# A change to a kernel

A Trainium2 kernel in raw Bass. Each change is traced through the code before it is run; then its result is given, and at the end why.

## The inputs

From the reference program:

~~~python
D_MODEL = 1024
BATCH = 1
SEQ = 1024
DEPTH = 2
DEC_BATCH = 8
DEC_SEQ = 1
PAST_LEN = 8192
PAGE_SIZE = 128
CONV_W = 4
D_RG = D_MODEL
RG_HEADS = 8
RG_BW = D_RG // RG_HEADS
RG_C = 8.0
D_ML = D_MODEL
ML_HEADS = 4
ML_DH = D_ML // ML_HEADS
D_RET = D_MODEL
RET_HEADS = 4
RET_DH = D_RET // RET_HEADS
N_BRANCH = 3
CHUNK = 128
ROPE_BASE = 10000.0
EPS = 1e-6
IN_SPLITS = (D_RG, D_RG, D_ML, D_ML, D_RET, D_RET, D_RET, D_RET, N_BRANCH * D_MODEL)
D_IN = 2 * D_RG + 2 * D_ML + 4 * D_RET + N_BRANCH * D_MODEL
kernel_name = 'hybrid_rglru_mlstm_retention_step'
~~~

The reference program's inputs, by name, type and shape:

~~~text
x_prompt: float32 [1, 1024, 1024]
x_sample: float32 [8, 1, 1024]
c_prompt: float32 [1, 1024]
c_sample: float32 [8, 1024]
state_rg_h: float32 [2, 8, 1024]
state_rg_conv: float32 [2, 8, 3, 1024]
state_ml_C: float32 [2, 8, 4, 256, 256]
state_ml_n: float32 [2, 8, 4, 256]
state_ml_m: float32 [2, 8, 4]
state_ml_conv: float32 [2, 8, 3, 1024]
state_ret_S: float32 [2, 8, 4, 256, 256]
w_ada: float32 [2, 1024, 3072]
b_ada: float32 [2, 3072]
norm_pre: float32 [2, 1024]
norm_post: float32 [2, 1024]
w_in: float32 [2, 1024, 11264]
rg_conv_w: float32 [2, 4, 1024]
rg_conv_b: float32 [2, 1024]
rg_w_a: float32 [2, 8, 128, 128]
rg_b_a: float32 [2, 1024]
rg_w_x: float32 [2, 8, 128, 128]
rg_b_x: float32 [2, 1024]
rg_lambda: float32 [2, 1024]
ml_conv_w: float32 [2, 4, 1024]
ml_conv_b: float32 [2, 1024]
ml_w_q: float32 [2, 4, 256, 256]
ml_w_k: float32 [2, 4, 256, 256]
ml_w_v: float32 [2, 4, 256, 256]
ml_w_if: float32 [2, 3072, 8]
ml_b_if: float32 [2, 8]
ml_skip: float32 [2, 1024]
ml_gn: float32 [2, 1024]
ret_gn: float32 [2, 1024]
w_out: float32 [2, 1024, 1024]
~~~

## The kernel

This version passes the check below. Parts that the changes do not touch are left out, as marked.

~~~python
from contextlib import ExitStack
import numpy as np
import concourse.bass as bass
from concourse import mybir
F32 = mybir.dt.float32
F32R = mybir.dt.float32r
ACT = mybir.ActivationFunctionType
ALU = mybir.AluOpType
P = 128
DEPTH, D, SEQ, NB = 2, 1024, 1024, 8
T = SEQ + NB
KT = D // P
NG, GW = 3, T // 3
HEADS, DH, CONV = 4, 256, 4
CH, NC = 128, SEQ // 128
EPS = 1e-6
RG_C = 8.0
PAST = 8192
NADA, NIN, NOUT = 3 * KT, 11 * KT, KT
NT = NIN + NOUT
XML0, RG0, RET0, ML0, OUT0 = 0, 8, 32, 72, 88
HCOL = 36
LOG1P_TERMS = [1.0 / n for n in (15, 13, 11, 9, 7, 5, 3)]
PAR = {}
# ... lines 25 to 30 left out
NPAR = _o
CR, CD = 8, 64
DMA_CREDIT = ("xsp0", "xsp1", "cs_st0", "cs_st1", "st_out")
N_PROJ = 3 * (NIN + NOUT)
def weight_order():
    xrg, zrg, xml, zml, q, k, v, g, ga, gb, gc = (range(8 * i, 8 * i + 8) for i in range(11))
    order = list(xml)
    for j in range(8):
        order += [xrg[j], zrg[j], ga[j]]
    for h in range(4):
        a, b = 2 * h, 2 * h + 1
        order += [q[a], q[b], k[a], k[b], v[a], v[b], g[a], gc[a], g[b], gc[b]]
    for h in range(4):
        a, b = 2 * h, 2 * h + 1
        order += [zml[a], gb[a], zml[b], gb[b]]
    return order
def build(nc, io):
    with ExitStack() as ctx:
        def sb(name, shape, dt=F32):
            return ctx.enter_context(nc.sbuf_tensor(name, shape, dt))
        def sem(name):
            return ctx.enter_context(nc.semaphore(name))
        ident = sb("ident", [P, P])
        ones = sb("ones", [P, P])
        mask = sb("mask", [P, P])
        dret = sb("dret", [P, 4, P])
# ... lines 57 to 87 left out
        nmrow = sb("nmrow", [4, SEQ])
        selh = sb("selh", [4, P])
# ... lines 90 to 93 left out
        sm = sb("sm", [P, 64])
# ... lines 95 to 97 left out
        W_SIZE = 15720
        work = sb("work", [P, W_SIZE])
        def wv(off, n):
            assert off + n <= W_SIZE
            return work[:, off:off + n]
        wada = [wv(o, KT * P) for o in (0, T, 7 * T, 8 * T, 9 * T)] + [wraw[0][:, :]]
        NWA = len(wada)
# ... lines 105 to 121 left out
        vt = wv(4 * T, 2 * T).rearrange("p (a t) -> p a t", a=2)
# ... lines 123 to 125 left out
        xc2 = wv(9 * T, 2 * T).rearrange("p (a t) -> p a t", a=2)
        dm = wv(11 * T, SEQ)
        B0 = 12 * T
        st = wv(B0, 514).rearrange("p (a e) -> p a e", a=2)
        wvv = wv(B0 + 514, 512).rearrange("p (i e) -> p i e", i=2)
# ... lines 131 to 134 left out
        sd = [wv(B1 + 1540 + 128 * i, 128) for i in range(2)]
        inter = wv(B1 + 1796, 257)
        hn = wv(B1 + 2053, 257)
        wqk = wv(B1, 1024).rearrange("p (m i j) -> p m i j", m=2, i=2)
        rtmp = [wv(B1 + T * i, T) for i in range(2)]
        psum = ctx.enter_context(nc.psum_tensor("psum", [P, 8, 512], F32))
        TK, ST, PN1, PN2, PS = 3, 4, 5, 6, 7
        own = {
            "pe": "mm ada_mm sq_used ab_mm gp_done tr_mm bc_mm rg_mm kv_mm st_mm num_mm ps_mm ht_mm qk_mm dm_mm vs_mm "
                  "vb_mm hs_mm red_mm osq_used",
            "act": "evac ada_out sqr rs_sqrt uH_ready wif_ready ab_out sig_done rows_in row_exp lam_exp "
                   "tr_out exr_exp bc_out rg_sig rg_ev rg_sq2 rg_sqrt kv_out in_done qk_ev vs_out "
                   "dm_exp cs_dec sq_done red_sqrt osq ors_sqrt",
            "dve": "ada_ready rs_var tmp_ready plane_ready zeroed xj_pad conv_done xc_ready row_abs lam_abs "
                   "stk_ready rg_xc rg_fac rg_y rope_done stt vw_done sd_done h_ready var_ready hn_ready ht_done "
                   "fold_zero g_mul br_done selh dm_arg dm_done dg_done cs_new red_in red_out ors_var xnew ldone",
            "pool": "hi_done split",
            "sp": "xsp0 xsp1 cs_st0 cs_st1 st_out sdone",
        }
        S = {n: sem(n) for names in own.values() for n in names.split()}
        for n in "settled ada_in0 ada_in1 ada_in2 ada_in3 ada_in4 ada_in5 const_in x_in par_in wraw0 wraw1 wt_in0 wt_in1 rgw_in0 rgw_in1 rope_in ml_in cs_in0 cs_in1 xt_in0 xt_in1 spill out_st".split():
            S[n] = sem(n)
        def open_balance(eng, who):
            for n in own[who].split():
                eng.sem_inc(S[n], CD if n in DMA_CREDIT else CR)
        def settle(eng):
            eng.sem_inc(S["settled"], 1)
        def pcol(name, i, n=1):
            return par[:, bass.ds(PAR[name][0] + i, n)]
        def tok(ap, g):
            return ap[:, g * GW:(g + 1) * GW]
        def gate_bank(n):
            return n if n < 3 else n % 2
        def evs(l, t, g):
            return l * N_PROJ + 3 * t + g + 1
        def mms(l, t, g):
            return (l * NT + t) * 3 + g + 1
        block = ctx.enter_context(nc.Block())
        def load_state(sp, n8, b):
            sp.wait_ge(S[f"cs_st{b % 2}"], CD + 64 * n8 + 16 * (b // 2))
            settle(sp)
            sp.wait_ge(S["hs_mm"], CR + 8 * n8 + b - 1)
            settle(sp)
            sp.dma_start(cst[b % 2][:, :, :], io["st_in"][n8, :, b]).then_inc(S[f"cs_in{b % 2}"], 16)
        @block.sync
        def _(sp):
# ... lines 181 to 188 left out
            with sp.Fori(0, DEPTH) as l:
# ... lines 190 to 205 left out
                with sp.Fori(0, KT // 2) as i:
                    for s in range(2):
# ... lines 208 to 210 left out
                        sp.wait_ge(S["xc_ready"], CR + KT * l + j + 1)
                        sp.dma_start(io["xc_d"][j], yj[s]).then_inc(S[f"xsp{s}"], 16)
                with sp.Fori(0, KT // 2) as i:
                    for s in range(2):
# ... lines 215 to 218 left out
                settle(sp)
                sp.dma_start(io["p_m"][l], mc[:, NC:NC + 1]).then_inc(S["out_st"], 16)
                sp.dma_start(io["s_m"][l], smx[:, 1, :]).then_inc(S["out_st"], 16)
                sp.dma_start(io["s_mconv"][l], mcsn[:, :, :, :]).then_inc(S["out_st"], 16)
                sp.dma_start(rope[:, :, :], io["rope"]).then_inc(S["rope_in"], 16)
                sp.dma_start(io["rg_h"][l], rhn[:, :, :]).then_inc(S["out_st"], 16)
                sp.dma_start(io["s_rconv"][l], rcsn[:, :, :, :]).then_inc(S["out_st"], 16)
                sp.dma_start(io["p_conv"][l], pcn[:, :, :, :]).then_inc(S["out_st"], 16)
                for ml in (False, True):
                    with sp.Fori(0, HEADS) as h:
                        n8 = 8 * l + 4 * ml + h
                        for b in range(2):
                            load_state(sp, n8, b)
                        if ml:
                            sp.wait_ge(S["br_done"], CR + n8)
                            sp.wait_ge(S["xsp0"], CD + 128 * (l + 1))
                            sp.wait_ge(S["xsp1"], CD + 128 * (l + 1))
                            settle(sp)
                            for a in range(2):
                                sp.dma_start(vt[:, a, :], io["xml_d"][2 * h + a]).then_inc(S["ml_in"], 16)
                                sp.dma_start(xc2[:, a, :], io["xc_d"][2 * h + a]).then_inc(S["ml_in"], 16)
                            sp.dma_start(wqk.rearrange("p m i j -> p (m i j)"), io["wqk"][l, h]).then_inc(S["ml_in"], 16)
                            sp.dma_start(wvv.rearrange("p i e -> p (i e)"), io["wv"][l, h]).then_inc(S["ml_in"], 16)
                        for b in range(NB):
                            sp.wait_ge(S["cs_new"], CR + 8 * n8 + b + 1)
                            settle(sp)
                            sp.dma_start(io["s_st"][n8, :, b], cst[b % 2][:, :, :]).then_inc(S[f"cs_st{b % 2}"], 16)
                            if b + 2 < NB:
                                load_state(sp, n8, b + 2)
# ... lines 248 to 253 left out
                        else:
                            sp.sem_inc(S["st_out"], 32)
                sp.wait_ge(S["out_st"], 96 * (l + 1))
                sp.wait_ge(S["st_out"], CD + 48 * 8 * (l + 1))
                for s in range(2):
                    sp.wait_ge(S[f"cs_st{s}"], CD + 64 * 8 * (l + 1))
                sp.sem_inc(S["sdone"], 1)
            sp.wait_ge(S["ldone"], CR + DEPTH)
            for k in range(KT):
                sp.dma_start(io["y"][k], xm[:, k, :]).then_inc(S["x_in"], 16)
            sp.wait_ge(S["x_in"], 48 * KT)
        @block.gpsimd
        def _(pool):
# ... lines 267 to 276 left out
                    pool.tensor_tensor(wL[s][:, :, :], raw, wH[s][:, :, :].bitcast(F32), ALU.subtract).then_inc(S["split"], 1)
# ... lines 278 to 298 left out
        def _(pe):
            open_balance(pe, "pe")
            def proj_group(l, t, s, g, hi=uH, lo=uL, bank=None, lag=3):
                if g == 0:
                    pe.wait_ge(S["split"], CR + l * NT + t + 1)
                pe.wait_ge(S["evac"], CR + evs(l, t, g) - lag)
                for k in range(KT):
                    for n, (w, x) in enumerate(((wH, hi), (wL, hi), (wH, lo))):
                        mm = pe.matmul(psum[:, g if bank is None else bank, 0:GW], w[s][:, k, :], x[:, k, g * GW:(g + 1) * GW],
                                       start=(k == 0 and n == 0), stop=(k == KT - 1 and n == 2))
                mm.then_inc(S["mm"], 1)
            def proj(l, t, s, lag=3):
                for g in range(NG):
                    proj_group(l, t, s, g, lag=lag)
            def proj_rising(l, t, first):
                pe.wait_ge(S["split"], CR + l * NT + t + 1)
                pe.wait_ge(S["evac"], CR + evs(l, t, 0) - 1)
                for k in range(KT):
                    pe.wait_ge(S["plane_ready"], CR + first + k + 1)
                    for g in range(NG):
                        for n, (w, x) in enumerate(((wH, uH), (wL, uH), (wH, uL))):
                            mm = pe.matmul(psum[:, g, 0:GW], w[0][:, k, :], x[:, k, g * GW:(g + 1) * GW],
                                           start=(k == 0 and n == 0), stop=(k == KT - 1 and n == 2))
                        if k == KT - 1:
                            mm.then_inc(S["mm"], 1)
            def gate_group(l, t0, n):
                proj_group(l, t0 + n // 3, (n // 3) % 2, n % 3, bank=gate_bank(n), lag=3 if n == 2 else 2)
# ... lines 326 to 328 left out
            with pe.Fori(0, DEPTH) as l:
# ... lines 330 to 358 left out
                def gate_sums(n, s):
                    pe.wait_ge(S["xc_ready"], CR + n + 1)
                    for g in range(NG):
                        pe.matmul(psum[0:HCOL, ST + g, 0:GW], fj[s][:, 0, :], tok(yj[s], g), start=False, stop=False,
                                  skip_group_check=True)
                        mm = pe.matmul(psum[0:HCOL, ST + g, 0:GW], fj[s][:, 1, :], xj[s][:, 3 + g * GW:3 + (g + 1) * GW],
                                       start=False, stop=True, skip_group_check=True)
                    mm.then_inc(S["gp_done"], 1)
# ... lines 367 to 406 left out
                def stage_a(n8, c, ml):
                    cs = slice(c * CH, (c + 1) * CH)
                    pe.wait_ge(S["kv_out"], CR + 8 * n8 + c)
                    for a in range(2):
                        pe.transpose(psum[:, TK, a * P:(a + 1) * P], kt[:, a, cs], ident[:, :])
                    for a in range(2):
                        if ml:
                            mm = pe.matmul(psum[:, TK, 256:512], vt[:, a, cs], wvv[:, a, :], start=(a == 0), stop=(a == 1))
                        else:
                            mm = pe.transpose(psum[:, TK, 256 + a * P:256 + (a + 1) * P], vt[:, a, cs], ident[:, :])
                    mm.then_inc(S["kv_mm"], 1)
                    pe.wait_ge(S["sd_done"], CR + 8 * n8 + c)
                    pe.wait_ge(S["ht_done"], CR + 8 * n8 + c - 2)
                    for a in range(2):
                        mm = pe.matmul(psum[:, ST, 0:CH], kt[:, a, cs], qt[:, a, cs], start=(a == 0), stop=(a == 1))
                    mm.then_inc(S["st_mm"], 1)
                def stage_b(n8, c, ml):
                    cs, e = slice(c * CH, (c + 1) * CH), 257 if ml else 256
                    pe.wait_ge(S["vw_done"], CR + 8 * n8 + c + 1)
                    pe.wait_ge(S["sd_done"], CR + 8 * n8 + c + 1)
                    pe.wait_ge(S["h_ready"], CR + 8 * n8 + c)
                    pe.wait_ge(S["in_done"], CR + 8 * n8 + c)
                    pe.wait_ge(S["stt"], CR + 9 * n8 + c + 1)
                    pe.matmul(psum[:, PN1, 0:e], sd[c % 2], vtok[c % 2][:, 0:e], start=True, stop=True)
                    if ml:
                        for a in range(2):
                            pe.matmul(psum[:, PN1, 300 + a:301 + a], ktok[c % 2][:, a * P:(a + 1) * P], vw[c % 2][:, 256:257],
                                      start=True, stop=True)
                    for a in range(2):
                        mm = pe.matmul(psum[:, PN2, 0:e], qt[:, a, cs], st[:, a, 0:e], start=(a == 0), stop=(a == 1))
                    mm.then_inc(S["num_mm"], 1)
                    for a in range(2):
                        mm = pe.matmul(psum[:, PS, 256 * a:256 * a + 256], ktok[c % 2][:, a * P:(a + 1) * P],
                                       vw[c % 2][:, 0:256], start=True, stop=True)
                    mm.then_inc(S["ps_mm"], 1)
                def stage_c(n8, c):
                    pe.wait_ge(S["hn_ready"], CR + 8 * n8 + c + 1)
                    pe.wait_ge(S["sd_done"], CR + 8 * n8 + min(c + 3, NC))
                    pe.wait_ge(S["ht_done"], CR + 8 * n8 + c)
                    for a in range(2):
                        mm = pe.transpose(psum[:, ST, (a + 1) * P:(a + 2) * P], hn[:, a * P:(a + 1) * P], ident[:, :])
                    mm.then_inc(S["ht_mm"], 1)
                def sample_rows(n8, b):
                    pe.wait_ge(S["dg_done"], CR + 8 * n8 + b + 1)
                    pe.matmul(psum[:, 2, 0:DH], ones[:, :], dg[:, :], start=True, stop=True).then_inc(S["vb_mm"], 1)
                def sample_query(n8, b):
                    pe.wait_ge(S["cs_new"], CR + 8 * n8 + b + 1)
                    for a in range(2):
                        o = 256 + a * NB + b
                        for d in range(2):
                            mm = pe.matmul(psum[:, 2, o:o + 1], cst[b % 2][:, d, a * P:(a + 1) * P], qs[:, 0, d, b:b + 1],
                                           start=(d == 0), stop=(d == 1))
                    mm.then_inc(S["hs_mm"], 1)
                def sample_sum(n8, r):
                    pe.wait_ge(S["red_in"], CR + 2 * n8 + 1 + r)
                    for d in range(2):
                        mm = pe.matmul(psum[:, TK, 16 * r:16 * r + 8], ones[:, :], sm2[:, 1 + r, 8 * d:8 * d + 8],
                                       start=(d == 0), stop=(d == 1))
                    mm.then_inc(S["red_mm"], 1)
                def chunks(l, h, n8, t0, ml):
                    for slot in range(NC + 2):
                        if slot < NC:
                            stage_a(n8, slot, ml)
                        if slot <= NC:
                            gate_group(l, t0, slot + 3)
                        if slot >= 2:
                            stage_c(n8, slot - 2)
                        if 1 <= slot <= NC:
                            stage_b(n8, slot - 1, ml)
                            sample_query(n8, slot - 1)
                        if slot == 0 and ml:
                            for d in range(2):
                                mm = pe.matmul(psum[:, 2, 300:308], ones[:, :], sm2[:, 6, 8 * d:8 * d + 8],
                                               start=(d == 0), stop=(d == 1))
                        if slot < NC:
                            sample_rows(n8, slot)
                        if slot >= NC:
                            if slot == NC:
                                pe.wait_ge(S["kv_out"], CR + 8 * n8 + NC)
                            sample_sum(n8, slot - NC)
                settle(pe)
                with pe.Fori(0, HEADS) as h:
                    n8 = 8 * l + h
                    t0 = RET0 + 10 * h
                    for m in range(6):
# ... lines 492 to 495 left out
                    pe.wait_ge(S["evac"], CR + evs(l, t0 + 5, 2))
                    chunks(l, h, n8, t0 + 6, False)
                settle(pe)
                with pe.Fori(0, HEADS) as h:
                    n8 = 8 * l + 4 + h
                    t0 = ML0 + 4 * h
                    pe.wait_ge(S["selh"], CR + 4 * l + h + 1)
                    pe.wait_ge(S["ht_done"], CR + 8 * n8)
                    pe.wait_ge(S["red_out"], CR + n8)
                    for a in range(2):
                        mm = pe.matmul(psum[:, TK + a, 0:512], selh[:, :], nmrow[:, 512 * a:512 * a + 512], start=True, stop=True)
                    mm.then_inc(S["dm_mm"], 1)
                    for n in range(3):
                        gate_group(l, t0, n)
                    pe.wait_ge(S["ml_in"], 96 * (4 * l + h) + 96)
                    pe.wait_ge(S["dm_arg"], CR + 4 * l + h + 1)
                    for n in range(12):
                        m, a, g = n // 6, (n // 3) % 2, n % 3
                        pe.wait_ge(S["qk_ev"], CR + 12 * (4 * l + h) + n - 3)
                        for i in range(2):
                            mm = pe.matmul(psum[:, TK + n % 4, 0:GW], wqk[:, m, i, a * P:(a + 1) * P],
                                           xc2[:, i, g * GW:(g + 1) * GW], start=(i == 0), stop=(i == 1))
                        mm.then_inc(S["qk_mm"], 1)
                    for a in range(2):
                        for i in range(2):
                            mm = pe.matmul(psum[:, PS, a * NB:(a + 1) * NB], wvv[:, i, a * P:(a + 1) * P], vt[:, i, SEQ:T],
                                           start=(i == 0), stop=(i == 1))
                    mm.then_inc(S["vs_mm"], 1)
                    pe.wait_ge(S["qk_ev"], CR + 12 * (4 * l + h) + 12)
                    pe.wait_ge(S["rope_done"], CR + n8 + 1)
                    pe.wait_ge(S["vs_out"], CR + 4 * l + h + 1)
                    chunks(l, h, n8, t0, True)
                for g in range(NG):
                    if g == 0:
                        pe.wait_ge(S["br_done"], CR + 8 * l + 8)
                    pe.matmul(psum[:, ST + g, 0:GW], zf[:, 0:1].to_broadcast([P, P]), ones[:, 0:1].to_broadcast([P, GW]),
                              start=True, stop=False, skip_group_check=True)
# ... lines 533 to 544 left out
        def _(act):
            open_balance(act, "act")
            def activate(*args, **kw):
                made = act.activation(*args, **kw)
                act.drain()
                return made
            def evacuate(l, t, dst, func=ACT.Copy, scale=1.0, groups=(0, 1, 2)):
                for g in groups:
                    act.wait_ge(S["mm"], CR + mms(l, t, g))
                    activate(dst[:, g * GW:(g + 1) * GW], psum[:, g, 0:GW], func, scale=scale).then_inc(S["evac"], 1)
            act.wait_ge(S["const_in"], 96)
            with act.Fori(0, DEPTH) as l:
# ... lines 557 to 633 left out
                def gate_out(l, n8, t0, n):
                    q, cs = n // 3, slice((n % 3) * GW, (n % 3 + 1) * GW)
                    if n == 0:
                        act.wait_ge(S["br_done"], CR + n8)
                    if n >= 3:
                        act.wait_ge(S["g_mul"], CR + 12 * n8 + n - 2)
                    act.wait_ge(S["mm"], CR + mms(l, t0 + q, n % 3))
                    if q % 2 == 0:
                        activate(tg[q // 2][:, cs], psum[:, gate_bank(n), 0:GW], ACT.Copy)
                    activate(tg[2][:, cs], psum[:, gate_bank(n), 0:GW], ACT.Sigmoid).then_inc(S["evac"], 1)
                def chunks(l, h, n8, t0, ml):
                    e = 257 if ml else 256
                    for slot in range(NC + 2):
                        if slot < NC:
                            b = slot
                            act.wait_ge(S["kv_mm"], CR + 8 * n8 + slot + 1)
                            act.wait_ge(S["ps_mm"], CR + 8 * n8 + slot - 1)
                            activate(ktok[slot % 2], psum[:, TK, 0:256], ACT.Copy)
                            activate(vtok[slot % 2][:, 0:256], psum[:, TK, 256:512], ACT.Copy).then_inc(S["kv_out"], 1)
                        if slot >= 2:
                            act.wait_ge(S["var_ready"], CR + 8 * n8 + slot - 1)
                            activate(sm[:, 13:14], sm[:, 12:13], ACT.Sqrt).then_inc(S["sq_done"], 1)
                        if slot < NC:
                            act.wait_ge(S[f"cs_in{b % 2}"], 64 * n8 + 16 * (b // 2) + 16)
                            settle(act)
                            sc = bc[:, bass.ds(h, 1), 1, b] if ml else rcol[:, bass.ds(12 + h, 1)]
                            activate(cst[b % 2][:, :, :], cst[b % 2][:, :, :], ACT.Copy, scale=sc).then_inc(S["cs_dec"], 1)
                        if slot <= NC:
                            gate_out(l, n8, t0, slot + 3)
                        if 1 <= slot <= NC:
                            c = slot - 1
                            act.wait_ge(S["num_mm"], CR + 8 * n8 + c + 1)
                            act.wait_ge(S["h_ready"], CR + 8 * n8 + c)
                            sc = ucol[:, c, 1, bass.ds(h, 1)] if ml else rcol[:, bass.ds(h, 1)]
                            settle(act)
                            activate(inter[:, 0:e], psum[:, PN2, 0:e], ACT.Copy, scale=sc).then_inc(S["in_done"], 1)
                    act.wait_ge(S["red_out"], CR + n8 + 1)
                    activate(sm2[:, 3, 8:16], sm2[:, 3, 0:8], ACT.Sqrt).then_inc(S["red_sqrt"], 1)
                with act.Fori(0, HEADS) as h:
# ... lines 673 to 678 left out
                    for a in range(2):
                        evacuate(l, t0 + 2 + a, kt[:, a, :], scale=DH ** -0.5)
                    act.wait_ge(S["br_done"], CR + n8)
                    for a in range(2):
                        evacuate(l, t0 + 4 + a, vt[:, a, :])
                    for n in range(3):
                        gate_out(l, n8, t0 + 6, n)
                    act.wait_ge(S["rope_done"], CR + n8 + 1)
                    chunks(l, h, n8, t0 + 6, False)
                with act.Fori(0, HEADS) as h:
                    n8 = 8 * l + 4 + h
                    t0 = ML0 + 4 * h
                    act.wait_ge(S["dm_arg"], CR + 4 * l + h + 1)
                    activate(dm, dm, ACT.Exp).then_inc(S["dm_exp"], 1)
                    for n in range(3):
                        gate_out(l, n8, t0, n)
                    for n in range(12):
                        act.wait_ge(S["qk_mm"], CR + 12 * (4 * l + h) + n + 1)
                        dst = (qt, kt)[n // 6][:, (n // 3) % 2, :]
                        activate(tok(dst, n % 3), psum[:, TK + n % 4, 0:GW], ACT.Copy,
                                       scale=(1.0, DH ** -0.5)[n // 6]).then_inc(S["qk_ev"], 1)
                    act.wait_ge(S["vs_mm"], CR + 4 * l + h + 1)
                    activate(qs[:, 2, :, :].rearrange("p a b -> p (a b)"), psum[:, PS, 0:16], ACT.Copy).then_inc(S["vs_out"], 1)
                    for a in range(2):
                        settle(act)
                        activate(xc2[:, a, :], xc2[:, a, :], ACT.Copy, scale=pcol("ml_skip", 2 * h + a))
                    act.wait_ge(S["rope_done"], CR + n8 + 1)
                    chunks(l, h, n8, t0, True)
                act.wait_ge(S["br_done"], CR + 8 * l + 8)
                for k in range(KT):
                    activate(uH[:, k, :], xm[:, k, :], ACT.Copy).then_inc(S["uH_ready"], 1)
                act.wait_ge(S["plane_ready"], CR + 2 * KT * (l + 1))
                with act.Fori(0, KT // 2) as i:
                    for s in range(2):
                        j = 2 * i + s
                        n = KT * l + j
                        for g in range(NG):
                            act.wait_ge(S["mm"], CR + mms(l, OUT0 + j, g))
                            settle(act)
                            activate(xm[:, bass.ds(j, 1), g * GW:(g + 1) * GW], psum[:, g, 0:GW].unsqueeze(1), ACT.Copy).then_inc(S["evac"], 1)
                        act.wait_ge(S["osq_used"], CR + n - 1)
                        settle(act)
                        activate(sq[s].unsqueeze(1), xm[:, bass.ds(j, 1), :], ACT.Square).then_inc(S["osq"], 1)
                act.wait_ge(S["ors_var"], CR + l + 1)
                activate(rs, rs, ACT.Sqrt).then_inc(S["ors_sqrt"], 1)
        @block.vector
        def _(dve):
            open_balance(dve, "dve")
            def fenced(op):
                def run(*args, **kw):
                    made = op(*args, **kw)
                    dve.drain()
                    return made
                return run
# ... lines 733 to 736 left out
            def log1p(z, z2, p):
                ts(p, z2, LOG1P_TERMS[0], None, ALU.mult)
                for c in LOG1P_TERMS[1:]:
                    stt_(p, p, c, z2, ALU.add, ALU.mult)
                stt_(p, p, 1.0, z, ALU.add, ALU.mult)
            def conv(x, y, name, j, state, new, pout):
                w = "rg_conv_w" if name == "rg" else "ml_conv_w"
                b = "rg_conv_b" if name == "rg" else "ml_conv_b"
                ts(y, x[:, 3:3 + T], pcol(w, 3 * KT + j), pcol(b, j), ALU.mult, ALU.add)
                for tap in (2, 1, 0):
                    stt_(y[:, 0:SEQ], x[:, tap:tap + SEQ], pcol(w, tap * KT + j), y[:, 0:SEQ], ALU.mult, ALU.add)
                    stt_(y[:, SEQ:T].unsqueeze(1), state[:, bass.ds(j, 1), tap, :], pcol(w, tap * KT + j),
                         y[:, SEQ:T].unsqueeze(1), ALU.mult, ALU.add)
                cp(new[:, bass.ds(j, 1), 0:2, :], state[:, bass.ds(j, 1), 1:3, :])
                cp(new[:, bass.ds(j, 1), 2, :], x[:, 3 + SEQ:3 + T].unsqueeze(1))
                return cp(pcn[:, pout, bass.ds(j, 1), :], x[:, SEQ:SEQ + 3].unsqueeze(1))
            memset(zf[:, :], 0.0)
            memset(mc[:, 0:1], 0.0).then_inc(S["zeroed"], 1)
            with dve.Fori(0, DEPTH) as l:
# ... lines 756 to 780 left out
                def low(k):
                    dve.wait_ge(S["uH_ready"], CR + 2 * KT * l + k + 1)
                    tt(uL[:, k, :], tmp_n[k % 2], uH[:, k, :].bitcast(F32), ALU.subtract).then_inc(S["plane_ready"], 1)
# ... lines 784 to 808 left out
                R = row
# ... lines 810 to 845 left out
                with dve.Fori(0, KT // 2) as i:
                    for s in range(2):
# ... lines 848 to 855 left out
                        dve.wait_ge(S["rg_sq2"], CR + n + 1)
                        stt_(rg["r"], rg["r"], 1.0, rg["t"], ALU.add, ALU.mult).then_inc(S["rg_fac"], 1)
                        tt(rg["i"], rg["i"], rg["xc"], ALU.mult)
                        dve.wait_ge(S["rg_sqrt"], CR + n + 1)
# ... lines 860 to 863 left out
                        cp(rhn[:, bass.ds(j, 1), :], rg["h"][:, SEQ - 1:T].unsqueeze(1))
                        tt(xm[:, bass.ds(j, 1), :], rg["h"].unsqueeze(1), rg["z"].unsqueeze(1), ALU.mult).then_inc(S["rg_y"], 1)
                def chunks(l, h, n8, t0, ml):
                    e = 257 if ml else 256
                    for slot in range(NC + 2):
                        if slot < NC:
                            sample_value(n8, slot)
                        if slot < NC:
                            c = slot
                            dve.wait_ge(S["kv_out"], CR + 8 * n8 + c + 1)
                            dve.wait_ge(S["ps_mm"], CR + 8 * n8 + c - 1)
                            if c == 0 and ml:
                                memset(vtok[0][:, 256:257], 1.0)
                                memset(vtok[1][:, 256:257], 1.0)
                            w = ucol[:, c, 3, bass.ds(h, 1)] if ml else rcol[:, bass.ds(4 + h, 1)]
                            ts(vw[c % 2][:, 0:e], vtok[c % 2][:, 0:e], w, None, ALU.mult).then_inc(S["vw_done"], 1)
                            dve.wait_ge(S["st_mm"], CR + 8 * n8 + c + 1)
                            if ml:
                                tt(sd[c % 2], psum[:, ST, 0:CH], dm[:, c * CH:(c + 1) * CH], ALU.mult).then_inc(S["sd_done"], 1)
                            else:
                                tt(sd[c % 2].unsqueeze(1), psum[:, ST, 0:CH].unsqueeze(1), dret[:, bass.ds(h, 1), :],
                                   ALU.mult).then_inc(S["sd_done"], 1)
                        if slot >= 2:
                            dve.wait_ge(S["sq_done"], CR + 8 * n8 + slot - 1)
                            rec(sm[:, 14:15], sm[:, 13:14])
                            ts(hn[:, 0:256], hn[:, 0:256], sm[:, 6:7], sm[:, 14:15], ALU.subtract, ALU.mult).then_inc(S["hn_ready"], 1)
                        if slot >= 2:
                            c = slot - 2
                            dve.wait_ge(S["ht_mm"], CR + 8 * n8 + c + 1)
                            for a in range(2):
                                src = psum[:, ST, (a + 1) * P:(a + 2) * P]
                                dst = vt[:, a, c * CH:(c + 1) * CH]
# ... lines 896 to 900 left out
                        if 1 <= slot <= NC:
# ... lines 902 to 911 left out
                            dve.wait_ge(S["ht_mm"], CR + 8 * n8 + c)
                            tt(hn[:, 0:e], inter[:, 0:e], psum[:, PN1, 0:e], ALU.add).then_inc(S["h_ready"], 1)
                            bn_stats(sm[:, 0:6], hn[:, 0:256])
                            if ml:
# ... lines 916 to 929 left out
                def gate_mul(l, n8, t0, n):
                    cs = slice((n % 3) * GW, (n % 3 + 1) * GW)
                    dve.wait_ge(S["evac"], CR + evs(l, t0 + n // 3, n % 3))
                    x = tg[n // 6][:, cs]
                    tt(x, x, tg[2][:, cs], ALU.mult).then_inc(S["g_mul"], 1)
                def sample_value(n8, b):
                    dve.wait_ge(S["vb_mm"], CR + 8 * n8 + b)
                    tt(dg[:, :].rearrange("p (a e) -> p a e", a=2), ident[:, :].unsqueeze(1).to_broadcast([P, 2, P]),
                       qs[:, 2, :, b:b + 1].to_broadcast([P, 2, P]), ALU.mult).then_inc(S["dg_done"], 1)
                def sample_update(n8, b):
                    dve.wait_ge(S["vb_mm"], CR + 8 * n8 + b + 1)
                    dve.wait_ge(S["cs_dec"], CR + 8 * n8 + b + 1)
                    for d in range(2):
                        v = cst[b % 2][:, d, :]
                        o = stt_(v, psum[:, 2, 0:DH], qs[:, 1, d, b:b + 1], v, ALU.mult, ALU.add)
                    o.then_inc(S["cs_new"], 1)
                def sample_heads(l, h, n8, ml):
# ... lines 947 to 950 left out
                    if ml:
                        o = cp(sm2[:, 4, 8:16], psum[:, 2, 300:308])
                    o.then_inc(S["red_in"], 1)
                    if ml:
                        stt_(sm2[:, 4, 0:8], sm2[:, 4, 8:16], -1.0, sm2[:, 4, 8:16], ALU.mult, ALU.max)
# ... lines 956 to 959 left out
                    tt(hs3, hs3, sm2[:, 5, 0:8].unsqueeze(1).to_broadcast([P, 2, NB]), ALU.subtract)
                    tt(sm2[:, 2, :], hs, hs, ALU.mult).then_inc(S["red_in"], 1)
                def sample_norm(l, h, n8, ml):
                    hs = sm2[:, 1, :]
                    hs3 = hs.rearrange("p (a b) -> p a b", a=2)
                    dve.wait_ge(S["red_mm"], CR + 2 * n8 + 2)
                    if ml:
                        ts(sm2[:, 3, 0:8], psum[:, TK, 16:24], 1.0 / DH, None, ALU.mult)
                        stt_(sm2[:, 3, 0:8], sm2[:, 4, 8:16], EPS, sm2[:, 3, 0:8], ALU.mult, ALU.add).then_inc(S["red_out"], 1)
                    else:
                        ts(sm2[:, 3, 0:8], psum[:, TK, 16:24], 1.0 / DH, EPS, ALU.mult, ALU.add).then_inc(S["red_out"], 1)
                    dve.wait_ge(S["red_sqrt"], CR + n8 + 1)
                    rec(sm2[:, 5, 8:16], sm2[:, 3, 8:16])
                    tt(hs3, hs3, sm2[:, 5, 8:16].unsqueeze(1).to_broadcast([P, 2, NB]), ALU.mult)
                    for a in range(2):
                        if ml:
                            stt_(vt[:, a, SEQ:T], hs[:, 8 * a:8 * a + 8], pcol("ml_gn", 2 * h + a), xc2[:, a, SEQ:T], ALU.mult, ALU.add)
                        else:
                            ts(vt[:, a, SEQ:T], hs[:, 8 * a:8 * a + 8], pcol("ret_gn", 2 * h + a), None, ALU.mult)
                def merge(l, h, n8):
                    tt(vt, vt, tg01, ALU.mult)
                    x2 = xm[:, bass.ds(2 * h, 2), :]
                    tt(x2, x2, vt, ALU.add).then_inc(S["br_done"], 1)
                settle(dve)
                with dve.Fori(0, HEADS) as h:
                    n8 = 8 * l + h
                    t0 = RET0 + 10 * h
                    dve.wait_ge(S["rope_in"], 16 * (l + 1))
                    dve.wait_ge(S["st_out"], CD + 48 * n8)
                    for q, x in ((1, qt), (3, kt)):
# ... lines 990 to 1000 left out
                    memset(st, 0.0).then_inc(S["stt"], 1)
                    nop().then_inc(S["rope_done"], 1)
                    for n in range(3):
                        gate_mul(l, n8, t0 + 6, n)
                    chunks(l, h, n8, t0 + 6, False)
                    merge(l, h, n8)
                settle(dve)
                with dve.Fori(0, HEADS) as h:
                    n8 = 8 * l + 4 + h
                    hh = 4 * l + h
                    t0 = ML0 + 4 * h
                    cp(selh[:, :], ident[0:4, bass.ds(h, 1)].to_broadcast([4, P])).then_inc(S["selh"], 1)
                    dve.wait_ge(S["dm_mm"], CR + hh + 1)
                    for c in range(NC):
                        o = ts(dm[:, c * CH:(c + 1) * CH], psum[:, TK + c // 4, (c % 4) * CH:(c % 4 + 1) * CH],
                               ucol[:, c, 0, bass.ds(h, 1)], 0.0, ALU.add, ALU.min)
                    o.then_inc(S["dm_arg"], 1)
                    dve.wait_ge(S["st_out"], CD + 48 * n8)
                    memset(st, 0.0).then_inc(S["stt"], 1)
                    dve.wait_ge(S["dm_exp"], CR + hh + 1)
                    d3 = dm.rearrange("p (c t) -> p c t", c=NC)
                    tt(d3, d3, mask[:, :].unsqueeze(1).to_broadcast([P, NC, CH]), ALU.mult)
# ... lines 1023 to 1031 left out
                    tt(mnn[:, :, :], mnn[:, :, :], nn3, ALU.add)
                    tt(nn3, mnn[:, :, :], qs[:, 0, :, :], ALU.mult)
                    nop().then_inc(S["rope_done"], 1)
                    for n in range(3):
                        gate_mul(l, n8, t0, n)
                    chunks(l, h, n8, t0, True)
                    merge(l, h, n8)
                for k in range(KT):
                    dve.wait_ge(S["uH_ready"], CR + 2 * KT * l + KT + k + 1)
                    tt(uL[:, k, :], xm[:, k, :], uH[:, k, :].bitcast(F32), ALU.subtract).then_inc(S["plane_ready"], 1)
                dve.wait_ge(S["osq_used"], CR + KT * (l + 1))
                ts(rs.rearrange("p (g t) -> p g t", g=NG), psum[:, ST:ST + NG, 0:GW], 1.0 / D, EPS, ALU.mult, ALU.add).then_inc(S["ors_var"], 1)
                dve.wait_ge(S["ors_sqrt"], CR + l + 1)
                rec(rs, rs)
                for k in range(KT):
# ... lines 1047 to 1050 left out
                    tt(x[:, SEQ:T], x[:, SEQ:T], gpo[:, k, 1:9], ALU.mult)
                    tt(x[:, SEQ:T], x[:, SEQ:T], xt[k % 2][:, SEQ:T], ALU.add).then_inc(S["xnew"], 1)
                nop().then_inc(S["ldone"], 1)
_OUTS = {
    "y": (KT, P, T), "rg_h": (DEPTH, P, KT, 9), "p_conv": (DEPTH, P, 2, KT, 3), "p_st": (DEPTH * 8, P, 2, DH),
# ... lines 1056 to 1059 left out
_SCRATCH = {"xkeep": (P, KT, T), "xml_d": (KT, P, T), "xc_d": (KT, P, T)}
# ... lines 1061 to 1116 left out
def kernel(**inputs):
# ... lines 1118 to 1121 left out
    io = {n: nc.dram_tensor("in_" + n, x.shape, mybir.dt.from_np(x.dtype), kind="ExternalInput").ap() for n, x in arrays.items()}
    io |= {n: nc.dram_tensor("out_" + n, s, F32, kind="ExternalOutput").ap() for n, s in _OUTS.items()}
    io |= {n: nc.dram_tensor("tmp_" + n, s, F32, kind="Internal").ap() for n, s in _SCRATCH.items()}
# ... lines 1125 to 1142 left out
~~~

## The check

Each version is built for the chip and then run in the instruction-level simulator with its race detector on. The run must end, and the outputs must be finite and agree with the reference within bounds. A version can fail by a data race, a semaphore race, a deadlock, NaN or inf, wrong values, a read of memory that it has not written, or a refusal by the build. The simulator fills memory that was never written with NaN and refuses most reads of bytes that still belong to an earlier tile. The race detector takes semaphore waits and drains, with what follows from them, as order. Queue order serves between TensorE's matmuls and transposes, except in the row-tile case below; on another engine it does not order a compute instruction's write after an earlier compute instruction's read, whatever the distance. It also counts as data races, when nothing orders them, two engines on one PSUM bank and 32-partition quadrant, reads included; two matmuls from different row tiles of one tiling mode into one bank and quadrant; and two Pool instructions in which different Q7 cores both read or both write the same 16 partitions, the cores being counted from each operand's start partition. A wait on an engine's compute instruction covers its earlier compute instructions. Most reads of SBUF or PSUM bytes last written under another tensor's name are refused, padding included.

## Change 1, to the kernel above

~~~diff
--- before.py
+++ after.py
@@ -147,12 +147,12 @@
                    "dm_exp cs_dec sq_done red_sqrt osq ors_sqrt",
             "dve": "ada_ready rs_var tmp_ready plane_ready zeroed xj_pad conv_done xc_ready row_abs lam_abs "
                    "stk_ready rg_xc rg_fac rg_y rope_done stt vw_done sd_done h_ready var_ready hn_ready ht_done "
-                   "fold_zero g_mul br_done selh dm_arg dm_done dg_done cs_new red_in red_out ors_var xnew ldone",
+                   "fold_zero g_mul xc_used br_done selh dm_arg dm_done dg_done cs_new red_in red_out ors_var xnew ldone",
             "pool": "hi_done split",
             "sp": "xsp0 xsp1 cs_st0 cs_st1 st_out sdone",
         }
         S = {n: sem(n) for names in own.values() for n in names.split()}
-        for n in "settled ada_in0 ada_in1 ada_in2 ada_in3 ada_in4 ada_in5 const_in x_in par_in wraw0 wraw1 wt_in0 wt_in1 rgw_in0 rgw_in1 rope_in ml_in cs_in0 cs_in1 xt_in0 xt_in1 spill out_st".split():
+        for n in "settled ada_in0 ada_in1 ada_in2 ada_in3 ada_in4 ada_in5 const_in x_in par_in wraw0 wraw1 wt_in0 wt_in1 rgw_in0 rgw_in1 rope_in xc_in ml_in cs_in0 cs_in1 xt_in0 xt_in1 spill out_st".split():
             S[n] = sem(n)
         def open_balance(eng, who):
             for n in own[who].split():
@@ -230,15 +230,18 @@
                         for b in range(2):
                             load_state(sp, n8, b)
                         if ml:
-                            sp.wait_ge(S["br_done"], CR + n8)
+                            sp.wait_ge(S["xc_used"], CR + n8)
                             sp.wait_ge(S["xsp0"], CD + 128 * (l + 1))
                             sp.wait_ge(S["xsp1"], CD + 128 * (l + 1))
                             settle(sp)
+                            sp.dma_start(wqk.rearrange("p m i j -> p (m i j)"), io["wqk"][l, h]).then_inc(S["xc_in"], 16)
+                            for a in range(2):
+                                sp.dma_start(xc2[:, a, :], io["xc_d"][2 * h + a]).then_inc(S["xc_in"], 16)
+                            sp.dma_start(wvv.rearrange("p i e -> p (i e)"), io["wv"][l, h]).then_inc(S["ml_in"], 16)
+                            sp.wait_ge(S["br_done"], CR + n8)
+                            settle(sp)
                             for a in range(2):
                                 sp.dma_start(vt[:, a, :], io["xml_d"][2 * h + a]).then_inc(S["ml_in"], 16)
-                                sp.dma_start(xc2[:, a, :], io["xc_d"][2 * h + a]).then_inc(S["ml_in"], 16)
-                            sp.dma_start(wqk.rearrange("p m i j -> p (m i j)"), io["wqk"][l, h]).then_inc(S["ml_in"], 16)
-                            sp.dma_start(wvv.rearrange("p i e -> p (i e)"), io["wv"][l, h]).then_inc(S["ml_in"], 16)
                         for b in range(NB):
                             sp.wait_ge(S["cs_new"], CR + 8 * n8 + b + 1)
                             settle(sp)
@@ -467,7 +470,7 @@
                     for slot in range(NC + 2):
                         if slot < NC:
                             stage_a(n8, slot, ml)
-                        if slot <= NC:
+                        if slot < NC:
                             gate_group(l, t0, slot + 3)
                         if slot >= 2:
                             stage_c(n8, slot - 2)
@@ -482,6 +485,7 @@
                             sample_rows(n8, slot)
                         if slot >= NC:
                             if slot == NC:
+                                gate_group(l, t0, slot + 3)
                                 pe.wait_ge(S["kv_out"], CR + 8 * n8 + NC)
                             sample_sum(n8, slot - NC)
                 settle(pe)
@@ -499,28 +503,30 @@
                 with pe.Fori(0, HEADS) as h:
                     n8 = 8 * l + 4 + h
                     t0 = ML0 + 4 * h
-                    pe.wait_ge(S["selh"], CR + 4 * l + h + 1)
+                    for n in range(2):
+                        gate_group(l, t0, n)
+                    pe.wait_ge(S["selh"], CR + 5 * l + h + 1)
                     pe.wait_ge(S["ht_done"], CR + 8 * n8)
+                    for a in range(2):
+                        mm = pe.matmul(psum[:, PN2 + a, 0:512], selh[:, :], nmrow[:, 512 * a:512 * a + 512], start=True, stop=True)
+                    mm.then_inc(S["dm_mm"], 1)
+                    pe.wait_ge(S["xc_in"], 48 * (4 * l + h) + 48)
                     pe.wait_ge(S["red_out"], CR + n8)
-                    for a in range(2):
-                        mm = pe.matmul(psum[:, TK + a, 0:512], selh[:, :], nmrow[:, 512 * a:512 * a + 512], start=True, stop=True)
-                    mm.then_inc(S["dm_mm"], 1)
-                    for n in range(3):
-                        gate_group(l, t0, n)
-                    pe.wait_ge(S["ml_in"], 96 * (4 * l + h) + 96)
-                    pe.wait_ge(S["dm_arg"], CR + 4 * l + h + 1)
                     for n in range(12):
                         m, a, g = n // 6, (n // 3) % 2, n % 3
-                        pe.wait_ge(S["qk_ev"], CR + 12 * (4 * l + h) + n - 3)
+                        pe.wait_ge(S["qk_ev"], CR + 12 * (4 * l + h) + n - 2)
                         for i in range(2):
-                            mm = pe.matmul(psum[:, TK + n % 4, 0:GW], wqk[:, m, i, a * P:(a + 1) * P],
+                            mm = pe.matmul(psum[:, TK + n % 3, 0:GW], wqk[:, m, i, a * P:(a + 1) * P],
                                            xc2[:, i, g * GW:(g + 1) * GW], start=(i == 0), stop=(i == 1))
                         mm.then_inc(S["qk_mm"], 1)
+                    pe.wait_ge(S["ml_in"], 48 * (4 * l + h) + 48)
+                    pe.wait_ge(S["dm_arg"], CR + 4 * l + h + 1)
                     for a in range(2):
                         for i in range(2):
                             mm = pe.matmul(psum[:, PS, a * NB:(a + 1) * NB], wvv[:, i, a * P:(a + 1) * P], vt[:, i, SEQ:T],
                                            start=(i == 0), stop=(i == 1))
                     mm.then_inc(S["vs_mm"], 1)
+                    gate_group(l, t0, 2)
                     pe.wait_ge(S["qk_ev"], CR + 12 * (4 * l + h) + 12)
                     pe.wait_ge(S["rope_done"], CR + n8 + 1)
                     pe.wait_ge(S["vs_out"], CR + 4 * l + h + 1)
@@ -688,17 +694,19 @@
                 with act.Fori(0, HEADS) as h:
                     n8 = 8 * l + 4 + h
                     t0 = ML0 + 4 * h
-                    act.wait_ge(S["dm_arg"], CR + 4 * l + h + 1)
-                    activate(dm, dm, ACT.Exp).then_inc(S["dm_exp"], 1)
-                    for n in range(3):
+                    for n in range(2):
                         gate_out(l, n8, t0, n)
                     for n in range(12):
+                        if n == 6:
+                            act.wait_ge(S["dm_arg"], CR + 4 * l + h + 1)
+                            activate(dm, dm, ACT.Exp).then_inc(S["dm_exp"], 1)
                         act.wait_ge(S["qk_mm"], CR + 12 * (4 * l + h) + n + 1)
                         dst = (qt, kt)[n // 6][:, (n // 3) % 2, :]
-                        activate(tok(dst, n % 3), psum[:, TK + n % 4, 0:GW], ACT.Copy,
+                        activate(tok(dst, n % 3), psum[:, TK + n % 3, 0:GW], ACT.Copy,
                                        scale=(1.0, DH ** -0.5)[n // 6]).then_inc(S["qk_ev"], 1)
                     act.wait_ge(S["vs_mm"], CR + 4 * l + h + 1)
                     activate(qs[:, 2, :, :].rearrange("p a b -> p (a b)"), psum[:, PS, 0:16], ACT.Copy).then_inc(S["vs_out"], 1)
+                    gate_out(l, n8, t0, 2)
                     for a in range(2):
                         settle(act)
                         activate(xc2[:, a, :], xc2[:, a, :], ACT.Copy, scale=pcol("ml_skip", 2 * h + a))
@@ -868,6 +876,18 @@
                     for slot in range(NC + 2):
                         if slot < NC:
                             sample_value(n8, slot)
+                        if slot >= 2:
+                            dve.wait_ge(S["sq_done"], CR + 8 * n8 + slot - 1)
+                            rec(sm[:, 14:15], sm[:, 13:14])
+                            ts(hn[:, 0:256], hn[:, 0:256], sm[:, 6:7], sm[:, 14:15], ALU.subtract, ALU.mult).then_inc(S["hn_ready"], 1)
+                        if slot < NC:
+                            c = slot
+                            dve.wait_ge(S["st_mm"], CR + 8 * n8 + c + 1)
+                            if ml:
+                                tt(sd[c % 2], psum[:, ST, 0:CH], dm[:, c * CH:(c + 1) * CH], ALU.mult).then_inc(S["sd_done"], 1)
+                            else:
+                                tt(sd[c % 2].unsqueeze(1), psum[:, ST, 0:CH].unsqueeze(1), dret[:, bass.ds(h, 1), :],
+                                   ALU.mult).then_inc(S["sd_done"], 1)
                         if slot < NC:
                             c = slot
                             dve.wait_ge(S["kv_out"], CR + 8 * n8 + c + 1)
@@ -877,16 +897,6 @@
                                 memset(vtok[1][:, 256:257], 1.0)
                             w = ucol[:, c, 3, bass.ds(h, 1)] if ml else rcol[:, bass.ds(4 + h, 1)]
                             ts(vw[c % 2][:, 0:e], vtok[c % 2][:, 0:e], w, None, ALU.mult).then_inc(S["vw_done"], 1)
-                            dve.wait_ge(S["st_mm"], CR + 8 * n8 + c + 1)
-                            if ml:
-                                tt(sd[c % 2], psum[:, ST, 0:CH], dm[:, c * CH:(c + 1) * CH], ALU.mult).then_inc(S["sd_done"], 1)
-                            else:
-                                tt(sd[c % 2].unsqueeze(1), psum[:, ST, 0:CH].unsqueeze(1), dret[:, bass.ds(h, 1), :],
-                                   ALU.mult).then_inc(S["sd_done"], 1)
-                        if slot >= 2:
-                            dve.wait_ge(S["sq_done"], CR + 8 * n8 + slot - 1)
-                            rec(sm[:, 14:15], sm[:, 13:14])
-                            ts(hn[:, 0:256], hn[:, 0:256], sm[:, 6:7], sm[:, 14:15], ALU.subtract, ALU.mult).then_inc(S["hn_ready"], 1)
                         if slot >= 2:
                             c = slot - 2
                             dve.wait_ge(S["ht_mm"], CR + 8 * n8 + c + 1)
@@ -973,9 +983,10 @@
                     tt(hs3, hs3, sm2[:, 5, 8:16].unsqueeze(1).to_broadcast([P, 2, NB]), ALU.mult)
                     for a in range(2):
                         if ml:
-                            stt_(vt[:, a, SEQ:T], hs[:, 8 * a:8 * a + 8], pcol("ml_gn", 2 * h + a), xc2[:, a, SEQ:T], ALU.mult, ALU.add)
+                            o = stt_(vt[:, a, SEQ:T], hs[:, 8 * a:8 * a + 8], pcol("ml_gn", 2 * h + a), xc2[:, a, SEQ:T], ALU.mult, ALU.add)
                         else:
-                            ts(vt[:, a, SEQ:T], hs[:, 8 * a:8 * a + 8], pcol("ret_gn", 2 * h + a), None, ALU.mult)
+                            o = ts(vt[:, a, SEQ:T], hs[:, 8 * a:8 * a + 8], pcol("ret_gn", 2 * h + a), None, ALU.mult)
+                    o.then_inc(S["xc_used"], 1)
                 def merge(l, h, n8):
                     tt(vt, vt, tg01, ALU.mult)
                     x2 = xm[:, bass.ds(2 * h, 2), :]
@@ -1004,15 +1015,15 @@
                         gate_mul(l, n8, t0 + 6, n)
                     chunks(l, h, n8, t0 + 6, False)
                     merge(l, h, n8)
+                cp(selh[:, :], ident[0:4, 0:1].to_broadcast([4, P])).then_inc(S["selh"], 1)
                 settle(dve)
                 with dve.Fori(0, HEADS) as h:
                     n8 = 8 * l + 4 + h
                     hh = 4 * l + h
                     t0 = ML0 + 4 * h
-                    cp(selh[:, :], ident[0:4, bass.ds(h, 1)].to_broadcast([4, P])).then_inc(S["selh"], 1)
                     dve.wait_ge(S["dm_mm"], CR + hh + 1)
                     for c in range(NC):
-                        o = ts(dm[:, c * CH:(c + 1) * CH], psum[:, TK + c // 4, (c % 4) * CH:(c % 4 + 1) * CH],
+                        o = ts(dm[:, c * CH:(c + 1) * CH], psum[:, PN2 + c // 4, (c % 4) * CH:(c % 4 + 1) * CH],
                                ucol[:, c, 0, bass.ds(h, 1)], 0.0, ALU.add, ALU.min)
                     o.then_inc(S["dm_arg"], 1)
                     dve.wait_ge(S["st_out"], CD + 48 * n8)
@@ -1035,6 +1046,7 @@
                     for n in range(3):
                         gate_mul(l, n8, t0, n)
                     chunks(l, h, n8, t0, True)
+                    cp(selh[:, :], ident[0:4, bass.ds(h + 1, 1)].to_broadcast([4, P])).then_inc(S["selh"], 1)
                     merge(l, h, n8)
                 for k in range(KT):
                     dve.wait_ge(S["uH_ready"], CR + 2 * KT * l + KT + k + 1)
~~~

### Trace

1. The diff, in order.
   - Semaphores: `xc_used` (dve, balance CR=8) and `xc_in` (DMA) are added.
   - SP: wqk and the xc2 loads now follow `xc_used` and count on `xc_in`. wvv also follows `xc_used` but counts on `ml_in`. vt keeps `br_done`.
   - PE chunks: `gate_group(slot + 3)` for slot 8 (n=11, bank 1) moves behind stage_c, stage_b and sample_query.
   - PE mLSTM head: gate groups 0 and 1 come first. The selh matmuls go to banks 6 and 7. The qk ring shrinks to banks 3-5. The `ml_in` wait becomes 48, and gate group 2 (bank 2) goes after vs_mm.
   - ACT head: gate_out 0 and 1 first, the dm Exp at n=6, gate_out 2 after vs_out.
   - DVE chunks: the order becomes hn, sd, vw.
   - DVE: `xc_used` is incremented at the end of sample_norm. selh is written before the loop and once after each head's chunks. The dm source moves to banks 6 and 7.

2. Do the DMA counts fit? `xc_in` gets wqk 16 + 2×16 = 48 per head; PE waits 48(4l+h)+48. `ml_in` gets wvv 16 + 2×16 = 48, with the same form. Each wait needs the full total. The next head's DMAs are issued only after `xc_used` of this head, which lies behind PE's wait. `xc_used` rises once per head of both kinds, so CR+n8 means all earlier heads are through sample_norm: 8+4 at l=0, h=0, and 8+15 at the last head.

3. Could the early loads overwrite live data? xc2 sits at 9T..11T; its last DVE read is in the instruction that increments `xc_used`, or earlier. wqk is B1..B1+1024, where ktok and vtok probably lie (those lines are left out). Their PE readers of c=7 are num_mm and ps_mm. `h_ready` of c=7 reads PN1 and inter, so it needs num_mm; ht_mm of c=7 comes later still on PE and DVE waits for it. wvv's last reader is stage_a(7), earlier on PE. The printed part is ordered.

4. selh: DVE increments 1 + 4 = 5 per layer; PE waits CR+5l+h+1. h=0, l=0: 9; h=3: 12; l=1, h=0: 14, after 5+1 increments. The last copy reads ident column 4, rows 0..3, inside [P,P]. Each overwrite follows DVE's `dm_mm` wait, so PE has read the old selector.

5. Banks 6 and 7 for dm: the previous readers are inter (ACT, bank 6) and the state update (DVE, bank 7). The PE wait `ht_done` >= CR+8*n8 sits behind DVE's `h_ready` of c=7, which consumes inter. vs_mm writes bank 7 after `dm_arg`, which follows the dm reads. Ordered.

6. qk ring: n - 2 with n%3. n=3 needs one evacuation, n=11 needs 9, so n=8 in bank 5 is evacuated. Bank 3 is guarded by `red_out`, bank 4 by `ht_done`. ACT's writes to qt without `dm_arg` follow gate_out(0), which waits `br_done` >= CR+n8.

7. DVE reorder: sd[c%2] is now written before the ps_mm wait. Is stage_b(c-2) finished with it? `st_mm` >= 8n8+c+1 covers all earlier PE instructions, and stage_b(c-2) ran in PE slot c-1. For c=0 and 1 the readers are the previous head's stage_b(6) and (7), earlier too. vw keeps its ps_mm wait. For a cycle: hn in slot s needs sq_done s-1, which needs ACT past kv_mm s+1; PE issues that first in stage_a(s), needing only kv_out s. No cycle there.

8. Gate group 11 in slot 8: ACT reaches gate_out(11) before in_done of c=7. PE must first pass stage_c(6) (hn_ready 7, from ACT's sqrt ahead of gate_out), stage_b(7) (in_done 7, from slot 7) and sample_query(7) (cs_new 8). The call of sample_update(7) is in the left-out part of DVE's chunks; its partners cs_dec and sample_rows run in slot 7. The printed lines show no cycle.

9. Gate group 2, writing. The previous contents of bank 2 are sample rows and hs columns. PE passed `red_in` in sample_sum, after DVE's read of the bank. The write itself is ordered.

10. Gate group 2, reading. ACT's gate_out(l,n8,t0,2) performs two activations over `psum[:, gate_bank(n), 0:GW]`, bank 2, columns 0..343, the second incrementing `evac`. What holds PE off bank 2 until then? After the group PE runs:
    - `qk_ev` 12(4l+h)+12: incremented before gate_out(2) on ACT.
    - `rope_done`: a DVE nop ahead of DVE's own gate_mul loop. Its left-out predecessors could order it only through the third `evac`; nothing printed shows such a wait, and DVE waits for that count later, in gate_mul(2).
    - `vs_out`: incremented just before gate_out(2).
    - stage_a(0): `kv_out` 8n8+0, `sd_done` 8n8+0 and `ht_done` 8n8-2, all met by earlier heads.
    - gate_group(3): bank 1, lag 2.

11. The lag in numbers: with B = l*N_PROJ + 3*t0, n=3 gives evs = B+4, and minus 2 is B+2. Groups 0 and 1 bring evac to B+2; group 2 brings it to B+3. So this wait does not cover gate_out(2). The split wait for t0+1 concerns the other weight slot and is no evident order after ACT's read.

12. The next PE instruction at slot 0 with ml is `pe.matmul(psum[:, 2, 300:308], ones[:, :], sm2[:, 6, 8 * d:8 * d + 8], ...)`. It writes bank 2, all quadrants, columns 300..307, inside ACT's 0..343. sample_rows(0) is safe through `dg_done`, since sample_value(0) follows gate_mul(2) and its evac wait; but it is issued after this matmul. Before the change, gate_out(2) preceded the qk evacuations on ACT, so the `qk_ev` wait closed this pair. The move takes that cover away.

13. Would timing hide it? gate_group(3) issues 24 matmuls, which may outlast ACT's reads. That is a distance in time, not an order. The Trainium skill's PSUM page says two engines on one bank and quadrant need a semaphore guard; the check also counts the unordered pair. The retention path lacks the 300:308 matmul, so the first meeting is the first mLSTM head, l=0, h=0.

14. Ranking: the unordered pair between ACT's group-2 read and PE's 300:308 write recurs in every mLSTM head, independent of values. The slot-8 placement is only a left-out question. The forecast is a data race on PSUM bank 2.

Verdict before the run: it fails with a data race (chance of passing: 7 in 100).

### Result

The version failed with a data race.

~~~text
PsumBankConflict: PSUM bank conflict (core 0): PE WRITE(psum) and the earlier Activation READ(psum) both use PSUM bank 2, partitions 0-31, and nothing orders them: the earlier instruction is Activation instruction #567 and engine PE is only synchronized with Activation instructions through #565.
Prior Instruction I-5693 : ACT Activation out=[dt.float32@work_set+8944:[[15720, 128], [1, 344]]] in=[dt.float32@psum_set+1024:[[4096, 128], [1, 344]], 0, 1, 0] func=ActivationFunctionType.Sigmoid  update:S[evac]++1
Current Instruction I-3731 :  PE Matmult out=[dt.float32@psum_set+1324:[[4096, 128], [1, 8]]] in=[dt.float32@sm2_set+96:[[128, 128], [1, 8]], dt.float32@ones_set:[[128, 128], [1, 128]]] start_tensor_calc=True stop_tensor_calc=False tile_size=(128, 128) tile_position=(0, 0) 
~~~

## Trying a fix

Steps 10 to 12 found it: Activation #567 is the Sigmoid of `gate_out(l, n8, t0, 2)`, reading 344 columns of bank 2; the matmul at float 1324 is `psum[:, 2, 300:308]`. PE is synchronized only through #565, before gate_out(2). PE needs this group's third `evac` before that matmul.

~~~diff
--- before.py
+++ after.py
@@ -531,4 +531,5 @@
                     pe.wait_ge(S["rope_done"], CR + n8 + 1)
                     pe.wait_ge(S["vs_out"], CR + 4 * l + h + 1)
+                    pe.wait_ge(S["evac"], CR + evs(l, t0, 2))
                     chunks(l, h, n8, t0, True)
                 for g in range(NG):
~~~

The `evac` increment sits on gate_out(2)'s second and last read of bank 2, so a wait for `CR + evs(l, t0, 2)` puts both reads before the 300:308 matmul. ACT needs only `mm` of group 2 there, already issued by PE, so no cycle arises; later evac increments follow the wait. The moved order of the mLSTM head stays. The remaining risk is a hidden fault, chiefly gate group 11 behind sample_query(7), whose DVE partner is left out. Chance of passing: 77 in 100.

The patched version passed the check.

The run confirms that the `evac` wait orders both reads of `gate_out` 2 and that gate group 11 behind `sample_query(7)` causes no deadlock under the check; the patched version was not run on a chip. It cures the fault. Standing before `chunks`, the wait also holds `stage_a(0)` and `gate_group` for n=3, whose overlap with `gate_out` 2 is given up. Directly before the `psum[:, 2, 300:308]` matmuls it would keep that overlap.

## Why change 1 failed

The deciding rule is in the check: two engines on one PSUM bank and quadrant must be ordered, whatever columns they use. The Trainium skill's PSUM page asks for a semaphore guard by bank and quadrant, and reports an error and wrong data when such accesses coincide. Before the change, `qk_ev` covered `gate_out` 2. Here `stage_a(0)` and 24 gate matmuls lie between, so whether a chip would meet it is not run.

The trace in hindsight. The forecast of the trace was right, by the true cause; steps 10 to 12 decided it and hold. Step 3 guessed where ktok and vtok lie, and steps 8 and 9 leaned on left-out parts of chunks and sample_heads. Step 10 relied on unseen predecessors of `rope_done`, and the message agrees that they give no order. The patched version keeps the slot-8 placement, so step 8's doubt about a cycle is settled under the check, as are the orders of steps 3 and 9. Step 14's claim that the pair recurs in every mLSTM head is not run, as the check stopped at the first pair.

To carry over. When a PSUM read moves later on its engine, list every wait on the other engine that covered it through a neighbouring increment. Then check the other engines' next accesses to any column of that bank in the same quadrants, reads and small side matmuls included.
